# A change to a kernel

A Trainium2 kernel in raw Bass. Each change is traced through the code before it is run; then its result is given, and at the end why.

## The inputs

From the reference program:

~~~python
D_MODEL = 1024
BATCH = 1
SEQ = 256
DEPTH = 1
GRID_W = 64
D_MIX = D_MODEL
HEAD_DIM = 64
N_Q_HEADS = 8
N_KV_HEADS = 2
GQA_GROUP = N_Q_HEADS // N_KV_HEADS
ATTN_W = N_Q_HEADS * HEAD_DIM
KV_W = N_KV_HEADS * HEAD_DIM
LRU_W = D_MIX - ATTN_W
LRU_BLOCKS = 8
LRU_BW = LRU_W // LRU_BLOCKS
LRU_C = 8.0
CONV_W = 4
CONV_PAD_L = 2
ROPE_THETA = 10000.0
ROPE_HALF = HEAD_DIM // 2
Q_BLOCK = 128
N_EXPERTS = 32
TOP_K = 4
D_FF = D_MODEL
SWIGLU_ALPHA = 1.702
SWIGLU_LIMIT = 7.0
MOE_BLOCK = 256
NORM_EPS = 1e-5
IN_W = ATTN_W + 2 * KV_W + 2 * LRU_W
DEPTH_2 = 2
MEM_LEN = 256
N_EVEN = (DEPTH_2 + 1) // 2
N_ODD = DEPTH_2 // 2
EPS = 1e-6
A_HEADS = 4
A_WIDTH = D_MODEL // 2
HEAD_DIM_2 = A_WIDTH // A_HEADS
IDX_HEADS = 16
IDX_DIM = 64
TOPK_MAX = 256
ROPE_THETA_2 = 500000.0
POOL_WINDOWS = (2, 4, 8, 16)
B_WIDTH = D_MODEL - A_WIDTH
POOL_GROUP = B_WIDTH // len(POOL_WINDOWS)
AB_SIZES = (A_WIDTH, A_WIDTH, A_WIDTH, B_WIDTH, IDX_HEADS * IDX_DIM, IDX_HEADS, IDX_DIM)
C_HEADS = 4
def setup_inputs(seed=0):
    out = dict(first_inputs(seed))
    for name, value in second_inputs(seed + 1).items():
        if name != "x":
            out[name + "_2"] = value
    return out
def setup_inputs(seed=0):
    import zlib
    import numpy as np
    out = dict(_drawn_inputs(seed))
    spreads = {}
    factors = {'b_gate': 7.039,
     'b_up': 8.0,
     'b_down': 6.932,
     'norm_cross_2': 8.0,
     'norm_mem_2': 5.876,
     'a_q_norm_2': 8.0,
     'a_k_norm_2': 8.0,
     'conv_b_in_2': 5.544,
     'conv_dw_b_2': 3.117,
     'conv_ln_b_2': 6.406,
     'cross_q_norm_2': 8.0,
     'cross_k_norm_2': 8.0}
    for name, (base, spread) in spreads.items():
        noise = np.random.default_rng([zlib.crc32(name.encode()), seed]).standard_normal(out[name].shape)
        drawn = base * np.exp(spread * noise) if base else spread * noise
        out[name] = __import__('jax').numpy.asarray(drawn.astype(out[name].dtype))
    for name, factor in factors.items():
        out[name] = (out[name] * factor).astype(out[name].dtype)
    return out
~~~

## The kernel

This version passes the check below. Parts that the changes do not touch are left out, as marked.

~~~python
from contextlib import ExitStack
import numpy as np
import concourse.bass as bass
from concourse import mybir
F32 = mybir.dt.float32
I32 = mybir.dt.int32
ALU = mybir.AluOpType
ACT = mybir.ActivationFunctionType
AX = mybir.AxisListType.X
P = 128
T = 256
D = 1024
C = D // P
# ... lines 14 to 21 left out
TAPS = 31
# ... lines 23 to 33 left out
AT = {}
N_UNITS = 0
for _name, _n in PLAN:
    AT[_name] = N_UNITS
# ... lines 38 to 52 left out
VECS = [("norm1", 8), ("norm2", 8), ("final", 8), ("mix0", 8), ("mix1", 8), ("cross0", 8), ("cross1", 8),
        ("mem0", 8), ("mem1", 8), ("ffn0", 8), ("ffn1", 8), ("gq", 1), ("gk", 1), ("conv_w", 16),
        ("conv_b", 4), ("lru_b", 16), ("lam", 8), ("attn_g", 4), ("lru_g", 4), ("aq", 1), ("ak", 1),
        ("pool_scale", 4), ("cin_b", 16), ("dw", 8 * TAPS), ("dw_b", 8), ("ln_g", 8), ("ln_b", 8),
# ... lines 57 to 62 left out
TABLES = [("cos1", T), ("sin1", T), ("cos2", T), ("sin2", T), ("cos3", T), ("sin3", T), ("rot1", P),
          ("rot2", P), ("rot3", P), ("ident", P), ("ones", P), ("heads", P), ("before", P), ("iota", T),
# ... lines 65 to 81 left out
class Chain:
    def __init__(self, eng, sem, offset=0):
        self.eng, self.sem, self.offset, self.n = eng, sem, offset, 0
    def mark(self, ins):
        ins.then_inc(self.sem, 1)
        self.n += 1
    def settle(self):
        self.eng.wait_ge(self.sem, self.offset + self.n)
    def link(self, ins):
        self.mark(ins)
        self.settle()
def build(nc, x, mem, stream, vecs, tables, moe_b, b_down, w_router, b_router, mem_kv, out):
    with ExitStack() as ctx:
# ... lines 95 to 101 left out
        xg = sb("xg", [P, C, T])
# ... lines 103 to 130 left out
        PS = [ctx.enter_context(nc.psum_tensor(f"bank{i}", [P, 512], F32)) for i in range(8)]
        def V(name, i=0, n=1):
            return vec[:, VAT[name] + i:VAT[name] + i + n]
        def tb(name):
            return tab[:, TAT[name]:TAT[name] + dict(TABLES)[name]]
        def reg(a, *shape, rows=P):
            n = int(np.prod(shape))
            v = B[0:rows, a:a + n]
            if len(shape) == 2:
                return v.rearrange("p (a b) -> p a b", a=shape[0])
            if len(shape) == 3:
                return v.rearrange("p (a b c) -> p a b c", a=shape[0], b=shape[1])
            return v
        def two(bank):
            return PS[bank][:, :].rearrange("p (a t) -> p a t", a=2)
# ... lines 146 to 204 left out
        def held(i, a):
            return ring[:, HELD + i, :].rearrange("p (a b) -> p a b", a=a)
        memT = held(0, 8)
        kst = [held(1, 8), ckn[1]]
        vst = [held(2, 2), cvt[1]]
        memn = held(3, 8)
        fh = [reg(512 * s, 2, T) for s in range(2)]
        fs = [reg(1024 + 512 * s, 2, T) for s in range(2)]
        hp = reg(0, 8, 286)
# ... lines 214 to 224 stand in the diff
        names = """x_loaded consts_loaded router_loaded mem_loaded bd_loaded pads_ready units_done
            sq_ready stat_mm std_ready xn_ready res_ready dve_chain act_chain
            xg_ready ssum_ready rb_ready un_ready down_mm
            lam_exp lx_ready xc_ready qraw_ready qsq_ready vk_ready lgate_ready hstat_mm hstd_ready rot_mm
            qn_ready lru_mm lru_ev lgsq_ready m_ready mult_ready lru_ready
            score_mm nmax_ready exp_done probs_ready pT_mm pT_ready o_mm o_ready
            osq_ready ostat_mm ostd_ready mixed_ready cv_mm
            rout_mm lg_ready gex_ready mask_ready cnt_mm flag_ready tok_mm tok_ready
            gt_mm gt_ready moe_mm xmoe_ready
            iq_ready iqrot_mm iqrot_read iqn_ready iw_ready iscore_mm relu_ready relu_used
# ... lines 235 to 241 stand in the diff
            y_zero wscat_mm chain chain2
            g_mm g_ready u_mm u_ready tg_mm tu_mm sig_in sig_ready h_ready""".split()
        M = {n: sem(f"moe_{n}") for n in moe_sem_names}
        def nth(n, w):
            return 2 * n + (w + 1)
        block = ctx.enter_context(nc.Block())
        @block.sync
        def _(sp):
            for dst, src in ((vec, vecs), (xT, x)):
                sp.dma_start(dst[:], src).then_inc(S["x_loaded"], 16)
            sp.dma_start(tab[:, TAT["ident"]:TAT["ones"] + P], tables[:, TAT["ident"]:TAT["ones"] + P])\
                .then_inc(S["x_loaded"], 16)
            for u in range(HELD):
                if u == 2:
                    for lo, hi in ((0, TAT["ident"]), (TAT["ones"] + P, NT)):
# ... lines 257 to 283 left out
        def _(pool):
# ... lines 285 to 287 left out
            pool.wait_ge(S["cv_ready"], 4)
            pool.dma_start(mem_kv[1], ring[:, HELD + 2, :]).then_inc(S["v_spilled"], 16)
            pool.wait_ge(S["memn_ready"], 16)
            pool.dma_start(mem_kv[2].rearrange("p (a t) -> p a t", a=8), xg[:, :, :]).then_inc(S["mem_back"], 16)
# ... lines 292 to 308 left out
            pool.memset(hp[:, :, 0:30], 0.0).then_inc(S["pads_ready"], 1)
# ... lines 310 to 312 left out
            pool.dma_start(xg[:, :, :], mem_kv[2].rearrange("p (a t) -> p a t", a=8)).then_inc(S["mem_back"], 16)
        @block.tensor
        def _(pe):
# ... lines 316 to 319 left out
            def stationary(u, dst, rhs, ready=None, after=None):
                await_unit(u)
                for m in range(2):
                    for k in range(C):
                        if ready is not None and m == 0:
                            pe.wait_ge(ready[0], ready[1] + k // ready[2] + 1)
                        mm = pe.matmul(dst[:, m, :], tile(u, m * C + k), rhs[:, k, :], start=(k == 0),
                                       stop=(k == C - 1))
                        if after is not None and (m, k) in after:
                            after[m, k]()
                mm.then_inc(S["units_done"], 1)
# ... lines 331 to 334 left out
            def stat(n):
                pe.wait_ge(S["ssum_ready"], n + 1)
                for b in range(2):
                    for c in range(2):
                        mm = pe.matmul(PS[stat_bank(n)][:, b:b + 1], sq[:, c, b * P:(b + 1) * P], tb("ones")[:, 0:1],
                                       start=(c == 0), stop=(c == 1))
                if n == 2:
                    for b in range(2):
                        mm = pe.matmul(PS[stat_bank(n)][:, 2 + b:3 + b], un[:, 0, b * P:(b + 1) * P],
                                       tb("ones")[:, 0:1], start=True, stop=True)
                mm.then_inc(S["stat_mm"], 1)
            def spread(n):
                pe.wait_ge(S["std_ready"], DEVS[n] + (4 if n == 2 else 2))
                for bank, src in ((4, nst), (7, nst2)) if n == 2 else ((stat_bank(n), nst),):
                    for b in range(2):
                        mm = pe.matmul(PS[bank][:, b * P:(b + 1) * P], src[:, b:b + 1].broadcast_to((P, P)),
                                       tb("ident"), start=True, stop=True)
                mm.then_inc(S["stat_mm"], 1)
            def first_unit(n, u, dst):
                stationary(u, dst, xg, gained(n), {(0, 7): lambda: stat(n), (1, 6): lambda: spread(n)})
            def output_linear(first, rhs, ready=None, fill=None):
                for j in range(4):
                    stationary(first + j, two(j), rhs, ready if j == 0 else None)
                    if fill and j == 0:
                        fill()
            def part_linear(u, bank, rhs, ks, opens, ready):
                if opens:
                    await_unit(u)
                for m in range(2):
                    for k in ks:
                        if m == 0 and ready:
                            pe.wait_ge(ready[0], ready[1] + k)
                        mm = pe.matmul(two(bank)[:, m, :], tile(u, m * C + k), rhs[:, k, :],
                                       start=(opens and m == 0 and k == ks[0]),
                                       stop=(not opens and k == ks[-1]), skip_group_check=True)
                if not opens:
                    mm.then_inc(S["units_done"], 1)
            def heads(first, count, score, output, fill=None, fill_sum=None):
# ... lines 373 to 376 left out
                def outputs(a):
# ... lines 378 to 381 left out
                    for kb in range(2):
                        for b in range(2):
                            mm = pe.transpose(bank[:, kb, b * P:(b + 1) * P],
                                              prob[:, a % 2, b, kb * P:(kb + 1) * P], tb("ident"))
# ... lines 386 to 401 left out
            stationary(AT["lru_x"], two(0), xg, gained(0))
            stat(0)
            stationary(AT["lru_x"] + 1, two(1), xg, None, {(0, 7): lambda: spread(0)})
# ... lines 405 to 445 left out
            def values(l, i, bank):
                b, hf = i // 2, i % 2
                for k in range(C):
                    u = AT[f"cv{l}"] + k // 2
                    if i == 0:
                        await_unit(u)
                        if l == 0:
                            pe.wait_ge(S["memn_ready"], k + 1)
                    at = D * (k % 2) + 512 * hf
                    mm = pe.matmul(PS[bank][:, :], (memn, xg)[l][:, k, b * P:(b + 1) * P],
                                   ring[:, slot_of(u), at:at + 512], start=(k == 0), stop=(k == C - 1))
                    if i == 3 and k % 2:
                        mm.then_inc(S["units_done"], 1)
                    elif k == C - 1:
                        mm.then_inc(S["cv_mm"], 1)
# ... lines 461 to 469 left out
            def memory_fill(a):
                if a < 2:
                    pe.wait_ge(S["cv_ready"], a + 1)
# ... lines 473 to 475 left out
                elif a == 6:
                    pe.wait_ge(S["cv_ready"], 4)
# ... lines 478 to 483 left out
            def memory_key(j):
                if j == 0:
                    pe.wait_ge(S["cv_ready"], 3)
# ... lines 487 to 731 left out
            def turn_index(i, bank, rhs):
# ... lines 733 to 738 left out
                pe.matmul(dst, tb("rot3"), rhs, start=True, stop=True).then_inc(S["iqrot_mm"], 1)
            def index_pair(j):
                return iqr[:, 2 * j:2 * j + 2, :]
            stationary(AT["iqa"], two(0), xg, gained(2), {(0, 7): lambda: stat(2)})
            stationary(AT["iqa"] + 1, two(1), xg, None, {(0, 1): lambda: spread(2)})
# ... lines 744 to 756 left out
            stationary(AT["iqb"], two(2), xn)
            turn_index(2, 6, tv[:, 0, 0:T])
            stationary(AT["iqb"] + 1, two(3), xn)
            turn_index(3, 7, index_pair(2))
            turn_index(4, 6, index_pair(3))
            def index_scores(p):
# ... lines 763 to 765 left out
                for b in range(2):
                    keys = (b + 1) * P
                    for h in (2 * p, 2 * p + 1):
                        rows = slice(IDX * (h % 2), IDX * (h % 2 + 1))
# ... lines 770 to 773 left out
            for j in range(4):
                if j >= 2:
                    pe.wait_ge(S["dqk_ready"], j - 1)
                stationary((AT["dq"] + j), two(2 + j % 2), xn)
# ... lines 778 to 782 left out
                pe.matmul(PS[4][:, :], tb("ones"), tsq[:, j % 2, :], start=True, stop=True)\
                    .then_inc(S["dstat_mm"], 1)
                pe.wait_ge(S["dqk_ready"], j + 1)
                pe.matmul(two(5), tb("rot2"), dqk[:, 2 * j:2 * j + 2, :], start=True, stop=True)\
                    .then_inc(S["drot_mm"], 1)
            pe.wait_ge(S["relu_ready"], 16)
            for j in range(2):
                stationary(AT["u"] + j, two(j), xn)
# ... lines 791 to 830 left out
            def cross(l):
                cq, c_o = AT[f"cq{l}"], AT[f"co{l}"]
                for j in range(4):
# ... lines 834 to 837 left out
                    else:
                        stationary(cq + j, two(j % 2), xn, normed(cross_norm(l)) if j == 1 else None)
# ... lines 840 to 844 left out
                else:
                    pe.wait_ge(S["kn_ready"], 4)
                    pe.wait_ge(S["cv_ready"], 8)
# ... lines 848 to 865 left out
            def head_sum(p):
                pe.wait_ge(S["cqsq_ready"], p + 1)
                for b in range(2):
                    at = T + 2 * (p % 4) + b
                    for c in range(2):
                        mm = pe.matmul(PS[5][:, at:at + 1], tsq[:, p % 2, c * T + b * P:c * T + (b + 1) * P],
                                       tb("ones")[:, 0:1], start=(c == 0), stop=(c == 1))
                mm.then_inc(S["cqstat_mm"], 1)
            def ffn(l):
                first, n = AT[f"ffn{l}"], cross_norm(l) + 1
                at = [first]
                for g in range(NG):
                    for kind in range(2):
                        bank = 4 + 2 * (g % 2) + kind
                        if g >= 2:
                            pe.wait_ge(S["f_h"], NG * l + g - 1)
                        if g == kind == 0:
                            first_unit(n, at[0], two(bank))
                        else:
                            stationary(at[0], two(bank), xn, normed(n) if g == 0 else None)
# ... lines 886 to 889 left out
            def down(l, g, at):
# ... lines 891 to 893 left out
                pe.wait_ge(S["f_h"], NG * l + g + 1)
                for m in range(C):
                    for kk in range(2):
                        mm = pe.matmul(PS[m // 2][:, (m % 2) * T:(m % 2 + 1) * T], tile(u, kk * C + m),
                                       fh[g % 2][:, kk, :], start=(g == 0 and kk == 0 and m % 2 == 0),
                                       stop=(g == NG - 1 and kk == 1), skip_group_check=True)
                    if g == NG - 1 and m % 2 and m < C - 1:
                        mm.then_inc(S["down_mm"], 1)
                mm.then_inc(S["units_done"], 1)
            cross(0)
            ffn(0)
            for j in range(8):
                if j >= 4:
                    pe.wait_ge(S["hp_ready"], j - 3)
                if j == 0:
# ... lines 909 to 958 stand in the diff
                key_scales(1, 1, 7)
            output_linear(AT["conv_out"], yc, (S["yc_ready"], 0, 1), spread_keys_again)
            cross(1)
            ffn(1)
            assert AT["ffn1"] + 3 * NG == N_UNITS
        @block.scalar
        def _(act):
            chain = Chain(act, S["act_chain"])
            def f(out_, in_, fn, **kw):
                return act.activation(out_, in_, fn, **kw)
# ... lines 969 to 976 left out
            def deviation(n, eps):
                act.wait_ge(S["stat_mm"], STATS[n] + 1)
                f(nst[:, :], PS[stat_bank(n)][:, 0:2], ACT.Sqrt, scale=1.0 / D, bias=V(eps)).then_inc(S["std_ready"], 1)
            def copy_spread(n):
                act.wait_ge(S["stat_mm"], STATS[n] + 2)
                f(rb[:, :], PS[7 if n == 2 else stat_bank(n)][:, 0:T], ACT.Copy).then_inc(S["rb_ready"], 1)
# ... lines 983 to 989 left out
            def heads(first, count, scale, src, evacuate, fill=None, fill_sum=None):
                def exps(a):
# ... lines 992 to 995 left out
                    for b in range(2):
                        at = 2 * (a % 4) + b
                        e_ = f(prob[:, a % 2, b, :], src(a)[:, b, :], ACT.Exp,
                               scale=rq[:, at:at + 1] if scale is rq else scale,
                               bias=small[:, 2 * (a % 2) + b:2 * (a % 2) + b + 1],
# ... lines 1001 to 1003 left out
                for a in range(first, first + count):
# ... lines 1005 to 1011 left out
                    f(pT[:, a % 2, :, :], two(6 + a % 2), ACT.Copy).then_inc(S["pT_ready"], 1)
# ... lines 1013 to 1019 left out
            chain.mark(f(small[:, 16:24], small[:, 16:24], ACT.Exp))
# ... lines 1021 to 1024 left out
            f(rmem, PS[7][:, 0:T], ACT.Sqrt, scale=1.0 / D, bias=V("eps6")).then_inc(S["mstd_ready"], 1)
            for j in range(2):
                act.wait_ge(S["units_done"], AT["q"] + j + 1)
                f(tsq[:, j, :], PS[2 + j][:, :], ACT.Square).then_inc(S["qsq_ready"], 1)
                f(qg[:, 2 * j:2 * j + 2, :], two(2 + j), ACT.Identity, scale=V("gq"))\
                    .then_inc(S["qraw_ready"], 1)
            for n in range(8):
# ... lines 1032 to 1036 left out
                for c in range(2):
                    ch = 2 * j + c
                    last = f((ii if kind else rr)[:, 4 * d + ch, :], two(GATE_BANKS[n])[:, c, :], ACT.Sigmoid,
                             bias=V("lru_b", 8 * kind + 4 * d + ch))
                last.then_inc(S["lru_ev"], 1)
            for j in range(2):
                act.wait_ge(S["hstat_mm"], j + 1)
                f(hstd[j], PS[6 + j][:, :], ACT.Sqrt, scale=1.0 / 64, bias=V("eps6")).then_inc(S["hstd_ready"], 1)
            for j in range(2):
                act.wait_ge(S["units_done"], AT["lru_gate"] + j + 1)
                f(lgate[:, 2 * j:2 * j + 2, :], two(j), ACT.Copy).then_inc(S["lgate_ready"], 1)
            act.wait_ge(S["units_done"], AT["kv"] + 1)
            f(tsq[:, 0, 0:T], PS[5][:, 0:T], ACT.Square).then_inc(S["qsq_ready"], 1)
            f(vt1[:, :, :], PS[5][:, T:2 * T].rearrange("p (a b) -> p a b", a=2), ACT.Copy)
            f(qg[:, 4, :], PS[5][:, 0:T], ACT.Identity, scale=V("gk")).then_inc(S["vk_ready"], 1)
            act.wait_ge(S["rot_mm"], 3)
            f(hstd[2], PS[4][:, 0:T], ACT.Sqrt, scale=1.0 / 64, bias=V("eps6")).then_inc(S["hstd_ready"], 1)
            act.wait_ge(S["lam_exp"], 2)
            act.wait_ge(S["lru_ev"], 8)
            for n in range(8):
                f(th[:, n, :], rr[:, n, :], ACT.Tanh, scale=small[:, 24 + n:25 + n])
            chain.mark(f(gtmp[:, :, :], lgate[:, :, :], ACT.Square))
            chain.settle()
            for n in range(8):
                last = f(rr[:, n, :], rr[:, n, :], ACT.Exp, scale=small[:, 8 + n:9 + n])
            last.then_inc(S["lgsq_ready"], 1)
            def copy_values(l, i, bank):
                if i < 3:
                    act.wait_ge(S["cv_mm"], 3 * l + i + 1)
                else:
                    act.wait_ge(S["units_done"], AT[f"cv{l}"] + 4)
                f(vst[l][:, i // 2, 512 * (i % 2):512 * (i % 2) + 512], PS[bank][:, :], ACT.Copy)\
                    .then_inc(S["cv_ready"], 1)
            def key_chunk(l, j, bank):
                act.wait_ge(S["units_done"], AT[f"ck{l}"] + j + 1)
                if 4 * l + j >= 2:
                    act.wait_ge(S["ksum_mm"], 4 * l + j - 1)
                f(tsq[:, j % 2, :], PS[bank][:, :], ACT.Square).then_inc(S["cksq_ready"], 1)
                for c in range(2):
                    last = f(kst[l][:, 2 * j + c, :], two(bank)[:, c, :], ACT.Identity, scale=V(f"ckg{l}", c))
                last.then_inc(S["ck_raw"], 1)
            def key_sum(j, bank):
                act.wait_ge(S["ksum_mm"], j + 1)
                chain.mark(f(ksum[:, 2 * j:2 * j + 2], PS[bank][:, T:T + 2], ACT.Copy))
            def group_deviation(g, bank):
                act.wait_ge(S["ostat_mm"], 2 - g)
                f(std[:, T * g:T * (g + 1)], bank[:, 0:T], ACT.Sqrt, scale=1.0 / 512, bias=V("eps5"))\
                    .then_inc(S["ostd_ready"], 1)
            def memory_fill(a):
                if a < 2:
                    copy_values(0, a + 2, a)
                elif a < 6:
                    key_chunk(0, a - 2, 0)
# ... lines 1090 to 1092 left out
                if a == 6:
                    group_deviation(1, PS[1])
                    chain.settle()
                    f(ksum[:, 0:8], ksum[:, 0:8], ACT.Sqrt, scale=1.0 / T, bias=V("eps6")).then_inc(S["kstd_ready"], 1)
# ... lines 1097 to 1099 left out
            for i in range(2):
                copy_values(0, i, i)
# ... lines 1102 to 1104 left out
            f(gtmp[:, :, :], gtmp[:, :, :], ACT.Sigmoid, scale=2.0 * float(np.sqrt(2.0 / np.pi)))\
                .then_inc(S["mult_ready"], 1)
            heads(0, 8, 0.125, lambda a: two(2 + a % 2),
                  lambda a, bank: f(at1[64 * (a // 4):64 * (a // 4) + 64, a % 4, :],
                                    bank[64 * (a // 4):64 * (a // 4) + 64, 0, :], ACT.Copy),
# ... lines 1110 to 1117 left out
            for g in range(4):
                act.wait_ge(S["tok_mm"], g + 1)
                f(xtok[:, g // 2, 512 * (g % 2):512 * (g % 2) + 512], PS[6 + g % 2][:, :], ACT.Identity,
                  scale=nst[:, g // 2:g // 2 + 1])\
                    .then_inc(S["tok_ready"], 1)
            act.wait_ge(S["lg_ready"], 2)
            for tk in range(2):
                last = f(exr[:, tk, :], lg[:, tk, 0:E], ACT.Exp, bias=gs[:, tk:tk + 1])
            last.then_inc(S["gex_ready"], 1)
            act.wait_ge(S["gt_mm"], 1)
            f(GT[:, :], PS[4][0:E, 0:T], ACT.Copy).then_inc(S["gt_ready"], 1)
            def copy_picked(n, w):
                act.wait_ge(M["xa_mm"], nth(n, w))
                f(xgt, PS[4][:, :], ACT.Copy).then_inc(M["xgt_ready"], 1)
            def copy_xs(n):
                act.wait_ge(M["xs_mm"], nth(n, 0))
                f(xs[:, :, :], PS[5][:, :].rearrange("p (c n) -> p c n", c=4), ACT.Copy).then_inc(M["xs_ready"], 1)
            def widen_xs(n):
                act.wait_ge(M["xs_ready"], nth(n, 0))
                f(xw[:, 0:4, 0:NARROW], xs[:, :, 0:NARROW], ACT.Copy)
                f(xw[:, 4:8, NARROW:WIDE], xs[:, :, NARROW:WIDE], ACT.Copy)
                act.wait_ge(M["xs_mm"], nth(n, 1))
                pb = PS[5][:, :].rearrange("p (c n) -> p c n", c=4)
                f(xw[:, 4:8, 0:NARROW], pb[:, :, 0:NARROW], ACT.Copy)
                f(xw[:, 0:4, NARROW:WIDE], pb[:, :, NARROW:WIDE], ACT.Copy).then_inc(M["xs_ready"], 1)
            def selected(n):
                act.wait_ge(M["selT_mm"], n + 1)
                f(selgT, PS[7][:, 0:T], ACT.Copy).then_inc(M["selT_ready"], 1)
            def halves(n, w):
                for kind in range(2):
                    name, dst = (("g", gA), ("u", uA))[kind]
                    act.wait_ge(M[f"{name}_mm"], nth(n, w))
                    f(dst[w], PS[4 + kind][:, :], ACT.Copy).then_inc(M[f"{name}_ready"], 1)
                act.wait_ge(M["sig_in"], nth(n, w))
                f(sg, ge, ACT.Sigmoid, scale=1.702).then_inc(M["sig_ready"], 1)
            def act_pass(n, wide):
                f(small[:, 24:25], V("eps6"), ACT.Sigmoid)
                if wide:
                    copy_picked(n, 1)
                    widen_xs(n)
                    halves(n, 0)
                    halves(n, 1)
                else:
# ... lines 1161 to 1163 left out
                    halves(n, 0)
# ... lines 1165 to 1169 left out
                if wide:
                    f(yS[:, 0:512], PS[6][:, :], ACT.Copy)
                    f(yS[:, 512:D], PS[7][:, :], ACT.Copy).then_inc(M["y_ready"], 1)
                else:
                    f(yS[:, 0:512], PS[6][:, :], ACT.Copy).then_inc(M["y_ready"], 1)
# ... lines 1175 to 1192 left out
            for j in range(4):
                act.wait_ge(S["moe_mm"], j + 1)
                f(xT[:, 2 * j:2 * j + 2, :], two(j), ACT.Copy).then_inc(S["xmoe_ready"], 1)
# ... lines 1196 to 1198 left out
            f(nst2[:, :], nst2[:, :], ACT.Sqrt, scale=1.0 / D, bias=V("eps6")).then_inc(S["std_ready"], 1)
# ... lines 1200 to 1202 left out
            f(tv[:, 0, 0:T], PS[5][:, 0:T], ACT.Copy).then_inc(S["iq_ready"], 1)
            f(iw[:, :, :], PS[5][:, T:T + 32].rearrange("p (a b) -> p a b", a=2), ACT.Copy, scale=1.0 / 32)\
                .then_inc(S["iw_ready"], 1)
            for j in range(2):
                act.wait_ge(S["units_done"], AT["iqb"] + j + 1)
                f(iqr[:, 4 + 2 * j:6 + 2 * j, :], two(2 + j), ACT.Copy).then_inc(S["iq_ready"], 1)
# ... lines 1209 to 1215 left out
            for j in range(4):
# ... lines 1217 to 1222 left out
                f(dqk[:, 2 * j:2 * j + 2, :], two(2 + j % 2), ACT.Identity, scale=V("aq" if j < 2 else "ak"))\
# ... lines 1224 to 1229 left out
                f(std[:, :], PS[4][:, :], ACT.Sqrt, scale=1.0 / P, bias=V("eps6")).then_inc(S["dstd_ready"], 1)
            for j in range(2):
                act.wait_ge(S["units_done"], AT["u"] + j + 1)
                f(up[:, 2 * j:2 * j + 2, 16:272], two(j), ACT.Copy).then_inc(S["u_ready"], 1)
            act.wait_ge(S["units_done"], AT["dv"] + 2)
            for b in range(2):
                f(dv[:, b, :], PS[6 + b][:, :], ACT.Copy).then_inc(S["dv_ready"], 1)
            act.wait_ge(S["relu_used"], 16)
            act.wait_ge(S["units_done"], AT["pool"] + 1)
            for g in range(4):
                f(mix[:, 4 + g, :], two(g // 2)[:, g % 2, :], ACT.Identity, scale=V("pool_scale", g))\
                    .then_inc(S["pool_mix"], 1)
            heads(8, 4, 1.0, lambda a: tv[:, a % 2, :].rearrange("p (b t) -> p b t", b=2),
                  lambda a, bank: f(mix[:, a - 8, :], bank[:, 0, :], ACT.Copy))
            def cross(l):
                for j in range(4):
# ... lines 1246 to 1255 left out
                    for c in range(2):
                        last = f(cqn[l][:, 2 * j + c, :], src[:, c, :], ACT.Identity,
                                 scale=V(f"cqg{l}", c))
                    last.then_inc(S["cq_raw"], 1)
                act.wait_ge(S["cqstat_mm"], 4 * l + 4)
                f(rq[:, :], PS[5][:, T:T + 8], ACT.Sqrt, scale=1.0 / T, bias=V("eps6")).then_inc(S["cqstd_ready"], 1)
                heads(12 + 4 * l, 4, rq, lambda a: two(2 + a % 2),
                      lambda a, bank: f(co[l][:, 2 * ((a - 12) % 4):2 * ((a - 12) % 4) + 2, :], bank, ACT.Copy))
            def ffn(l):
                for g in range(NG):
                    if g == 0:
                        await_first(cross_norm(l) + 1)
                    else:
                        act.wait_ge(S["units_done"], AT[f"ffn{l}"] + ffn_gate_unit(g) + 1)
                    f(fs[g % 2][:, :, :], two(4 + 2 * (g % 2)) if g else un[:, :, :], ACT.Sigmoid)\
                        .then_inc(S["f_sig"], 1)
            norm(3)
            cross(0)
# ... lines 1274 to 1290 stand in the diff
                    act.wait_ge(S["units_done"], AT["conv_in"] + j + 1)
                if j >= 2:
# ... lines 1293 to 1311 stand in the diff
            act.wait_ge(S["lnsum_mm"], 2)
            f(std[:, 0:T], PS[1][:, 0:T], ACT.Sqrt, scale=1.0 / D, bias=V("eps6")).then_inc(S["lnstd_ready"], 1)
            act.wait_ge(S["ksum_mm"], 8)
            f(ksum[:, 8:16], PS[5][:, 0:8], ACT.Sqrt, scale=1.0 / T, bias=V("eps6")).then_inc(S["kstd_ready"], 1)
# ... lines 1316 to 1323 stand in the diff
            ffn(1)
        @block.vector
        def _(dve):
            chain = Chain(dve, S["dve_chain"])
            link, mark, settle = chain.link, chain.mark, chain.settle
            tt, ts, stt = dve.tensor_tensor, dve.tensor_scalar, dve.scalar_tensor_tensor
            def gains(n, j, gain):
                if n == 0:
                    dve.wait_ge(S["x_loaded"], 48)
# ... lines 1333 to 1336 left out
                for c in (2 * j, 2 * j + 1):
                    g = gfm[:, c:c + 1] if n == 2 else V(gain, c)
                    ts(xg[:, c, :], xT[:, c, :], g, None, ALU.mult).then_inc(S["xg_ready"], 1)
            def add_squares(n, j):
                dve.wait_ge(S["sq_ready"], 4 * n + j + 1)
                settle()
# ... lines 1343 to 1348 left out
                if j:
                    o = tt(sq[:, 0:2, :], sq[:, 0:2, :], sq[:, 2 * j:2 * j + 2, :], ALU.add)
                    if j < 3:
                        mark(o)
# ... lines 1353 to 1358 left out
            def normalize(n):
                dve.wait_ge(S["xg_ready"], C * n + C)
                dve.wait_ge(S["rb_ready"], SCALED[n] + 1)
                for j in range(4):
                    tt(xn[:, 2 * j:2 * j + 2, :], xg[:, 2 * j:2 * j + 2, :], over(rb[:, :], 2), ALU.mult)\
# ... lines 1364 to 1377 left out
            def heads(first, count, scale, between=None, sparse=False):
                def maxima(a):
# ... lines 1380 to 1385 left out
                    if sparse:
                        src = tv[:, a % 2, :].rearrange("p (b t) -> p b t", b=2)
                        link(stt(src, bank, scale, pen[:, :, :], ALU.mult, ALU.add))
# ... lines 1389 to 1391 left out
                    if scale is rq:
                        at = 2 * (a % 4)
                        stt(nmax, mx[:, :], -1.0, rq[:, at:at + 2], ALU.mult, ALU.mult).then_inc(S["nmax_ready"], 1)
                    else:
                        ts(nmax, mx[:, :], -1.0 if sparse else -scale, None, ALU.mult).then_inc(S["nmax_ready"], 1)
# ... lines 1397 to 1416 left out
            mark(tt(gfm[:, :], V("final", 0, C), V("mix0", 0, C), ALU.mult))
            mark(tt(gf2[:, :], V("final", 0, C), V("final", 0, C), ALU.mult))
            ea, rate_n, rate_p = small[:, 16:24], small[:, 8:16], small[:, 24:32]
            link(ts(rate_n, V("lam", 0, 8), -1.0, None, ALU.mult))
            ts(ea, V("lam", 0, 8), 0.0, None, ALU.max)
# ... lines 1422 to 1443 left out
            for c in range(4):
                dve.wait_ge(S["lx_ready"], c // 2 + 1)
                link(ts(xc[:, c, :], lxp[:, c, 0:T], V("conv_w", 4 * c), V("conv_b", c), ALU.mult, ALU.add))
                for t in range(1, 4):
                    o = stt(xc[:, c, :], lxp[:, c, t:t + T], V("conv_w", 4 * c + t), xc[:, c, :],
# ... lines 1449 to 1452 left out
            def rotated(src, rot, n, dst, cos, sin):
                link(tt(tv[:, 0, 0:n * T].rearrange("p (a t) -> p a t", a=n), src, over(tb(cos), n), ALU.mult))
                link(tt(tv[:, 1, 0:n * T].rearrange("p (a t) -> p a t", a=n), rot, over(tb(sin), n), ALU.mult))
# ... lines 1456 to 1460 left out
            def memory(l):
                for k in range(C):
                    stt((memn, xg)[l][:, k, :], memT[:, k, :], V(f"mem{l}", k), rmem, ALU.mult, ALU.mult)\
# ... lines 1464 to 1479 left out
            mark(tt(kz[0:64, 0, :], qg[0:64, 4, :], rinv[0:64, 0:T], ALU.mult))
# ... lines 1481 to 1589 left out
            def swiglu(n, e, w, wide, step):
                shape = "p (k c h) -> p k c h"
                mb = mbias[:, bass.ds(e * 16, 16)].rearrange(shape, k=2, c=4)
                bias = [mb[:, kind, :, w:w + 1] if wide else mb[:, kind, :, :] for kind in range(2)]
# ... lines 1594 to 1633 left out
            with dve.If(most < WIDE + 1):
                first = Chain(dve, M["chain"])
# ... lines 1636 to 1644 left out
            with dve.Else():
                first = Chain(dve, M["chain"])
# ... lines 1647 to 1666 left out
            for k in range(C):
                mark(stt(xT[:, k, :], xT[:, k, :], V("final", k), PS[4][:, 0:T], ALU.mult, ALU.mult))
            settle()
            def index_rotary(i, j, bank):
# ... lines 1671 to 1675 left out
                link(tt(iqt[:, :, :], pair, over(tb("cos3"), 2), ALU.mult))
                tt(turned, two(bank), over(tb("sin3"), 2), ALU.mult).then_inc(S["iqrot_read"], 1)
# ... lines 1678 to 1683 left out
            link(tt(iqt[:, 0, :], tv[:, 0, 0:T], tb("cos3"), ALU.mult))
            tt(iqt[:, 1, :], PS[6][:, 0:T], tb("sin3"), ALU.mult).then_inc(S["iqrot_read"], 1)
# ... lines 1686 to 1712 left out
            far = tb("far").rearrange("p (b t) -> p b t", b=2)
            mark(dve.memset(sc[:, 0, P:T], FAR))
            for b in range(2):
                keys = (b + 1) * P
                mark(tt(sc[:, b, 0:keys], sc[:, b, 0:keys], far[:, b, 0:keys], ALU.add))
            settle()
            for rnd in range(ROUNDS):
                for b in range(2):
                    mark(dve.max(m8b[:, b, :], sc[:, b, 0:(b + 1) * P]))
                settle()
                for b in range(2):
                    seen = sc[:, b, 0:(b + 1) * P]
                    mark(dve.match_replace(seen, m8b[:, b, :], seen, TAKEN))
                settle()
            link(ts(pen[:, :, :], sc[:, :, :], 0.5 * (FAR + TAKEN), 1.0e30, ALU.is_le, ALU.mult))
            link(stt(pen[:, :, :], pen[:, :, :], -1.0e30, tb("far").rearrange("p (b t) -> p b t", b=2),
# ... lines 1729 to 1734 left out
            rc = tb("rcount").rearrange("p (g t) -> p g t", g=4)
            for g in range(4):
                w = w2 if g % 2 else w1
                mark(tt(iqt[:, 0, 16 * g:16 * g + 16], w[:, g, 16:32], rc[:, g, :], ALU.mult))
                link(stt(iqt[:, 1, :], w[:, g, 16:272], 0.5 ** (g + 1), up[:, g, 16:272], ALU.mult, ALU.subtract))
                mark(dve.tensor_copy(w1[:, g, 16:256], iqt[:, 1, 16:256]))
# ... lines 1741 to 1753 left out
            def ffn(l):
                for g in range(NG):
                    n = NG * l + g
                    dve.wait_ge(S["f_sig"], n + 1)
# ... lines 1758 to 1760 left out
                    tt(fh[g % 2][:, :, :], ub, fs[g % 2][:, :, :], ALU.mult).then_inc(S["f_h"], 1)
# ... lines 1762 to 1771 left out
            cross(0)
            ffn(0)
            norm(5, "mix1", AT["conv_in"], 0)
            dve.wait_ge(S["pads_ready"], 8)
            def gated(j):
                dve.wait_ge(S["conv_sig"], j + 1)
                stt(hp[:, j, 30:30 + T], two(j % 4)[:, 0, :] if j else un[:, 0, :], V("cin_b", j), csg[:, j % 2, :], ALU.add, ALU.mult)\
                    .then_inc(S["hp_ready"], 1)
            gated(0)
# ... lines 1781 to 1787 stand in the diff
                        if t == 0:
                            dve.wait_ge(S["hp_ready"], c + 1)
                            mark(ts(hc[:, c, :], hp[:, c, 0:T], w, V("dw_b", c), ALU.mult, ALU.add))
                        else:
                            dve.wait_ge(S["dve_chain"], last[c])
                            o = stt(hc[:, c, :], hp[:, c, t:t + T], w, hc[:, c, :], ALU.mult, ALU.add)
                            if t < TAPS - 1:
                                mark(o)
                            else:
                                o.then_inc(S["hc_dve"], 1)
                        last[c] = chain.n
                        steps += 1
                        if steps % 16 == 0 and gates < C:
                            gated(gates)
# ... lines 1802 to 1809 stand in the diff
                tt(pair, pair, over(rinv[:, 0:T], 2), ALU.subtract).then_inc(S["lnd_ready"], 1)
            dve.wait_ge(S["lnstd_ready"], 1)
            link(dve.reciprocal(rinv[:, 0:T], std[:, 0:T]))
            for c in range(C):
                stt(hc[:, c, :], hc[:, c, :], V("ln_g", c), rinv[:, 0:T], ALU.mult, ALU.mult)\
                    .then_inc(S["lnz_ready"], 1)
            for c in range(C):
                dve.wait_ge(S["lnsig_ready"], c + 1)
                stt(yc[:, c, :], hc[:, c, :], V("ln_b", c), sq[:, c, :], ALU.add, ALU.mult)\
# ... lines 1819 to 1834 left out
def lay_out_stream(a):
# ... lines 1836 to 1844 left out
    for kind, name in enumerate(("lru_wa", "lru_wi")):
        for d in range(2):
            for c in range(4):
                for h in range(2):
                    r = slice(64 * h, 64 * h + 64)
# ... lines 1850 to 1854 left out
    for e in range(E):
        for i, name in enumerate(("w_gate", "w_up", "w_down")):
# ... lines 1857 to 1887 left out
def lay_out_vectors(a):
# ... lines 1889 to 1891 left out
    for name, value in (("norm1", a["norm1_g"][0]), ("norm2", a["norm2_g"][0]), ("final", a["final_g"]),
# ... lines 1893 to 1903 left out
                        ("dw_b", a["conv_dw_b_2"][0]), ("ln_g", a["conv_ln_g_2"][0]),
# ... lines 1905 to 1909 left out
    put("dw", a["conv_dw_w_2"][0].reshape(TAPS, C, P).transpose(2, 1, 0).reshape(P, C * TAPS))
# ... lines 1911 to 1913 left out
def rotary(heads_at, half, inv, positions):
    cos, sin, rot = np.ones((P, T), np.float32), np.zeros((P, T), np.float32), np.zeros((P, P), np.float32)
# ... lines 1916 to 1924 left out
def lay_out_tables():
# ... lines 1926 to 1933 left out
    for n, (cos, sin, rot) in enumerate((rotary((0, 32, 64, 96), 16, axial, (tok // 64, tok % 64) * 2),
# ... lines 1935 to 1940 left out
    put("ident", np.eye(P, dtype=f))
    put("ones", np.ones((P, P), f))
# ... lines 1943 to 1978 left out
~~~

## The check

Each version is built for the chip and then run in the instruction-level simulator with its race detector on. The run must end, and the outputs must be finite and agree with the reference within bounds. A version can fail by a data race, a semaphore race, a deadlock, NaN or inf, wrong values, a read of memory that it has not written, or a refusal by the build. The simulator fills memory that was never written with NaN and refuses most reads of bytes that still belong to an earlier tile. The race detector takes semaphore waits and drains, with what follows from them, as order. Queue order serves between TensorE's matmuls and transposes, except in the row-tile case below; on another engine it does not order a compute instruction's write after an earlier compute instruction's read, whatever the distance. It also counts as data races, when nothing orders them, two engines on one PSUM bank and 32-partition quadrant, reads included; two matmuls from different row tiles of one tiling mode into one bank and quadrant; and two Pool instructions in which different Q7 cores both read or both write the same 16 partitions, the cores being counted from each operand's start partition. A wait on an engine's compute instruction covers its earlier compute instructions. Most reads of SBUF or PSUM bytes last written under another tensor's name are refused, padding included.

## Change 1, to the kernel above

~~~diff
--- before.py
+++ after.py
@@ -214,11 +214,6 @@
         hc = reg(2304, 8, T)
         yc = reg(4352, 8, T)
         csg = reg(6400, 2, T)
-        ON_PE = (7,)
-        NDIAG = 17
-        fold = reg(7000, 64)
-        diag = reg(7064, NDIAG, 64)
-        crossed = csg[:, 0, :]
         GATE_BANKS = (4, 5, 6, 7, 0, 1, 4, 5)
         hstd = [std[:, :], prob[:, 0, :, :].rearrange("p b t -> p (b t)"), prob[:, 1, 0, :]]
         landed = [sem(f"landed{s}") for s in range(RING)]
@@ -235,7 +230,7 @@
             dqk_ready dsq_ready dstat_mm dstd_ready drot_mm dqn_ready dv_ready u_ready pooled_ready pool_mix
             msq_ready mstat_mm mstd_ready memn_ready ck_raw cksq_ready kstd_ready krec_ready kb_mm kn_ready
             cv_ready k_spilled v_spilled kv_back mem_back ksum_mm cq_raw cqsq_ready cqstat_mm cqstd_ready
-            f_sig f_h conv_sig hp_ready diag_ready dwc_mm cross_ready hc_pe hc_dve lnsum_mm lnd_ready lnsq_ready
+            f_sig f_h conv_sig hp_ready diag_ready hc_dve lnsum_mm lnd_ready lnsq_ready
             lnstd_ready lnz_ready lnsig_ready yc_ready out_stored""".split()
         S = {n: sem(n) for n in names}
         moe_sem_names = """sel_ready selg_ready selT_mm selT_ready xa_mm xgt_ready xs_mm xs_ready y_mm y_ready
@@ -909,50 +904,31 @@
                     first_unit(5, AT["conv_in"], two(0))
                 else:
                     stationary(AT["conv_in"] + j, two(j % 4), xn, normed(5) if j == 1 else None)
-            c = ON_PE[0]
-            pe.wait_ge(S["hp_ready"], c + 1)
-            halves = slice(0, 64), slice(64, P)
-            for t in range(TAPS):
-                pe.wait_ge(S["diag_ready"], t + 1)
-                for h in range(2):
-                    mm = pe.matmul(PS[4 + t % 2][halves[(h + t) % 2], 0:T], diag[halves[h], t % NDIAG, :],
-                                   hp[halves[h], c, t:t + T], start=(t < 2), stop=(t == TAPS - 2),
-                                   skip_group_check=True)
-                mm.then_inc(S["dwc_mm"], 1)
-            def join_classes():
-                pe.wait_ge(S["cross_ready"], 1)
-                for h in range(2):
-                    mm = pe.matmul(PS[4][halves[h], 0:T], tb("ident")[:, halves[1 - h]], crossed,
-                                   start=False, stop=True, skip_group_check=True)
-                mm.then_inc(S["dwc_mm"], 1)
             pe.wait_ge(S["mem_back"], 32)
             for j in range(4):
                 if j >= 2:
                     pe.wait_ge(S["ck_raw"], 4 + j - 1)
-                stationary(AT["ck1"] + j, two(2 + j % 2), xg)
-                if j == 0:
-                    join_classes()
+                else:
+                    pe.wait_ge(S["hp_ready"], 5 + j)
+                stationary(AT["ck1"] + j, two(j % 2), xg)
                 if j:
                     key_sums(1, j - 1, 5, 2 * j - 2)
             key_sums(1, 3, 5, 6)
-            for i in range(2):
-                values(1, i, 6 + i)
-            for i, c in enumerate((0, 1, 2, 3) + ON_PE + (4, 5, 6)):
-                if c in ON_PE:
-                    pe.wait_ge(S["hc_pe"], ON_PE.index(c) + 1)
-                else:
-                    pe.wait_ge(S["hc_dve"], c + 1)
-                mm = pe.matmul(PS[0][:, 0:T], tb("ones"), hc[:, c, :], start=(i == 0), stop=(i == C - 1))
+            for i in range(3):
+                if i == 2:
+                    pe.wait_ge(S["cv_ready"], 4 + 1)
+                values(1, i, 6 + i % 2)
+            for c in range(C):
+                pe.wait_ge(S["hc_dve"], c + 1)
+                mm = pe.matmul(PS[0][:, 0:T], tb("ones"), hc[:, c, :], start=(c == 0), stop=(c == C - 1))
             mm.then_inc(S["lnsum_mm"], 1)
-            pe.wait_ge(S["cv_ready"], 4 + 1)
-            values(1, 2, 6)
+            pe.wait_ge(S["cv_ready"], 4 + 2)
+            values(1, 3, 7)
             for j in range(4):
                 pe.wait_ge(S["lnsq_ready"], j + 1)
                 for c in (2 * j, 2 * j + 1):
                     mm = pe.matmul(PS[1][:, 0:T], tb("ones"), sq[:, c, :], start=(c == 0), stop=(c == C - 1))
             mm.then_inc(S["lnsum_mm"], 1)
-            pe.wait_ge(S["cv_ready"], 4 + 2)
-            values(1, 3, 7)
             def spread_keys_again():
                 pe.wait_ge(S["cv_ready"], 8)
                 key_scales(1, 0, 4)
@@ -1274,17 +1250,7 @@
             norm(4)
             ffn(0)
             norm(5)
-            for h in range(2):
-                chain.mark(f(fold[64 * h:64 * (h + 1), :], tb("ident")[64 * h:64 * (h + 1), 64 * h:64 * (h + 1)], ACT.Copy))
-            def tap(t):
-                f(diag[:, t % NDIAG, :], fold, ACT.Copy, scale=V("dw", ON_PE[0] * TAPS + t))\
-                    .then_inc(S["diag_ready"], 1)
             for j in range(8):
-                if j == 2:
-                    chain.settle()
-                for t in range(3 * j - 6, min(3 * j - 3, NDIAG)):
-                    if j >= 2:
-                        tap(t)
                 if j == 0:
                     await_first(5)
                 else:
@@ -1293,19 +1259,10 @@
                     act.wait_ge(S["hp_ready"], j - 1)
                 f(csg[:, j % 2, :], two(j % 4)[:, 1, :] if j else un[:, 1, :], ACT.Sigmoid, bias=V("cin_b", 8 + j))\
                     .then_inc(S["conv_sig"], 1)
-            for t in range(NDIAG, TAPS):
-                act.wait_ge(S["dwc_mm"], t - NDIAG + 1)
-                tap(t)
-            act.wait_ge(S["dwc_mm"], TAPS - 1)
-            act.wait_ge(S["hp_ready"], C)
-            f(crossed, PS[5][:, 0:T], ACT.Copy).then_inc(S["cross_ready"], 1)
-            key_chunk(1, 0, 2)
-            act.wait_ge(S["dwc_mm"], TAPS + 1)
-            f(hc[:, ON_PE[0], :], PS[4][:, 0:T], ACT.Identity, bias=V("dw_b", ON_PE[0])).then_inc(S["hc_pe"], 1)
-            for j in range(1, 4):
-                key_chunk(1, j, 2 + j % 2)
-            for i in range(2):
-                copy_values(1, i, 6 + i)
+            for j in range(4):
+                key_chunk(1, j, j % 2)
+            for i in range(3):
+                copy_values(1, i, 6 + i % 2)
             for j in range(4):
                 act.wait_ge(S["lnd_ready"], j + 1)
                 f(sq[:, 2 * j:2 * j + 2, :], hc[:, 2 * j:2 * j + 2, :], ACT.Square).then_inc(S["lnsq_ready"], 1)
@@ -1316,8 +1273,7 @@
             for c in range(C):
                 act.wait_ge(S["lnz_ready"], c + 1)
                 f(sq[:, c, :], hc[:, c, :], ACT.Sigmoid, bias=V("ln_b", c)).then_inc(S["lnsig_ready"], 1)
-            for i in range(2, 4):
-                copy_values(1, i, 6 + i % 2)
+            copy_values(1, 3, 7)
             norm(6)
             cross(1)
             norm(7)
@@ -1781,7 +1737,7 @@
             gated(1)
             steps, gates = 0, 2
             last = {}
-            for group in ((0, 1), (2, 3), (4, 5, 6)):
+            for group in ((0, 1), (2, 3), (4, 5), (6, 7)):
                 for t in range(TAPS):
                     for c in group:
                         w = V("dw", c * TAPS + t)
@@ -1802,8 +1758,7 @@
                             gates += 1
             assert gates == C
             dve.wait_ge(S["lnsum_mm"], 1)
-            dve.wait_ge(S["hc_dve"], 7)
-            dve.wait_ge(S["hc_pe"], 1)
+            dve.wait_ge(S["hc_dve"], 8)
             link(ts(rinv[:, 0:T], PS[0][:, 0:T], 1.0 / D, None, ALU.mult))
             for j in range(4):
                 pair = hc[:, 2 * j:2 * j + 2, :]
~~~

### Trace

1. Hunks in order.
 - Allocation: `ON_PE`, `NDIAG`, `fold`, `diag` and `crossed` go. `hc`, `yc` and `csg` keep their offsets.
 - Names: `dwc_mm`, `cross_ready` and `hc_pe` go; `diag_ready` stays.
 - TensorE: the diagonal convolution in banks 4/5 and `join_classes` go. `ck1` moves from banks 2/3 to 0/1 and gains waits `hp_ready` 5 + j for j < 2. `values(1, 2)` moves ahead of the layer-norm sum, `values(1, 3)` between the two sums. The sum waits on `hc_dve` for all 8 channels.
 - ScalarE: tap building, `crossed` and the `hc[7]` evacuation go. Key chunks read banks 0/1, three value copies come early, and the fourth stays late.
 - VectorE: groups become (0,1), (2,3), (4,5), (6,7); the sum waits for `hc_dve` 8.

2. Removed names. Printed uses of `fold`, `diag`, `crossed`, `hc_pe`, `dwc_mm`, `cross_ready` all lie in removed lines. `diag_ready` stays allocated with nobody incrementing or waiting. Nothing printed refers to a missing name.

3. Does each channel of `hc` get written once and counted correctly? At t=0, `ts(hc[:, c, :], hp[:, c, 0:T] ...)` starts the channel; taps 1 to 30 accumulate, and t=30 increments `hc_dve`. Group (0,1) gives counts 1, 2; (4,5) gives 5, 6; (6,7) gives 7, 8. TensorE waits `c + 1`, so c=0 waits 1 and c=7 waits 8, matching the completion order. The bias `dw_b` comes in at t=0 for channel 7, as the deleted Identity did. Each tap waits `last[c]`, set after that channel's preceding mark, so same-engine read-after-write is covered, which the Trainium skill's VectorE page requires. At t=30 `last[c]` receives the current `chain.n`, but the channel has no later tap.

4. Gate schedule. `gated(0)` and `gated(1)` run first. Steps 16, 32, 48, 64, 80, 96 run gates 2 to 7. Group (2,3) begins after step 62, when gates 2 and 3 are in; group (4,5) after 124 and (6,7) after 186, when all are in. `gates == C` holds, with 248 steps in all.

5. Bank 0: can `ck1` unit 0 overwrite a live gate? `conv_in` 4 occupies bank 0. VectorE reads its half in `gated(4)`, which increments `hp_ready` to 5, having waited `conv_sig` 5, which covers ScalarE's sigmoid read. TensorE waits `hp_ready` 5 + 0 = 5. Bank 1: `conv_in` 5, `gated(5)`, count 6; TensorE waits 6. Both match exactly. `conv_in` 6 and 7 in banks 2 and 3 are not touched by `ck1`, so `gated(6)` and `gated(7)` may still be reading them.

6. Reuse inside `ck1`. j=2 writes bank 0 again and waits `ck_raw` 4 + 1 = 5: four increments from l=0 plus `key_chunk(1, 0)`. j=3 writes bank 1 and waits 6. The increment is on the last Identity, after the Square, so both readers are covered. `tsq`: chunk j=2 waits `ksum_mm` 5, i.e. `key_sums(1, 0)`, the reader of `tsq[:, 0]`; j=3 waits 6. The first two chunks wait 3 and 4, reached for l=0.

7. Does the layer-norm sum in bank 0 collide with ScalarE still reading `ck1` unit 2 there? `PS[0][:, 0:T]` is written with waits on `hc_dve`, which says nothing of ScalarE. Earlier in TensorE's queue, however, stands `if i == 2: pe.wait_ge(S["cv_ready"], 4 + 1)`. The fifth `cv_ready` is `copy_values(1, 0)`, after all four `key_chunk` calls on ScalarE. A wait on it covers those reads of banks 0 and 1, so the bank 1 square sum is covered too.

8. Banks 6 and 7. Values 0 and 1 go to 6 and 7. Value 2 writes 6 after `cv_ready` 5, the copy of value 0. Value 3 writes 7 after `cv_ready` 6, the copy of value 1. ScalarE's copies wait `cv_mm` 4, 5, 6; `copy_values(1, 3, 7)` waits `units_done` at `AT["cv1"] + 4`, incremented by i=3. Final `cv_ready` is 8, as `spread_keys_again` expects before banks 4 and 7 get key scales.

9. Earlier readers of banks 4 to 7. `ffn(0)` used them; `down` waits the corresponding `f_h`, which VectorE gives after reading. The norm-5 spread is read before `xn` is produced, and `conv_in` 1 waits on normalized data. So dropping the old `hp_ready` 8 wait leaves no printed reader of bank 5, 6 or 7 open. Key sums occupy bank 5 columns 0 to 7, read by ScalarE after `ksum_mm` 8.

10. Is there a cycle? TensorE's wait for `hp_ready` 6 needs `gated(5)`, hence `conv_sig` 6, hence `conv_in` 5, already issued, and `hp_ready` 4 for `csg` reuse. ScalarE's j=7 sigmoid needs `hp_ready` 6 and `conv_in` 7, both ahead. `ck1` 2 needs chunk 0, which needs only `ck1` 0 and old sums. Value 2 needs copy 0, which follows chunk 3; chunk 3 needs `ck1` 3 and `ksum_mm` 6, issued earlier. The sum needs VectorE taps only, and VectorE waits `lnsum_mm` only after finishing them. ScalarE copies value 2 before waiting `lnd_ready`, and TensorE issued value 2 before the sum. Value 3 needs copy 1, which waits for nothing later. No cycle forms.

11. Layer-norm buffers. VectorE waits `lnsum_mm` 1, so TensorE's reads of `hc` precede the subtraction; `hc_dve` 8 covers its own final taps. ScalarE's sigmoid writes `sq` after `lnsum_mm` 2, past TensorE's square reads. `conv_out` reuses banks 0 and 1 behind `yc_ready`, which follows `lnstd_ready` and hence the bank 1 Sqrt.

12. Earlier writes to `kst[1]` and `vst[1]`. Chunks may start before gates 6 and 7 finish, and value 2 lands before the layer norm. The allocations of `ckn[1]` and `cvt[1]` are left out, so an alias cannot be checked; no printed line shows one. The `xg` contents come in under `mem_back` 32, unchanged, and values 0 to 3 all read them before `conv_out`.

13. The riskiest new access is the sum in bank 0 against chunk 2's read, closed by `pe.wait_ge(S["cv_ready"], 4 + 1)`; next is `ck1` over gates, closed by `hp_ready` 5 + j. Counts, banks and values agree, so a pass is expected, with the unseen aliases as the residual risk.

Verdict before the run: it passes the check (chance of passing: 90 in 100).

### Result

The version passed the check. It also gave the right result on a Trainium2 chip.

## Why change 1 passed

A near version failed with a data race:

~~~text
PsumBankConflict: PSUM bank conflict (core 0): PE WRITE(bank2) and the earlier Activation READ(bank2) both use PSUM bank 2, partitions 0-31, and nothing orders them: the earlier instruction is Activation instruction #552 and engine PE is only synchronized with Activation instructions through #549.
Prior Instruction I-4921 : ACT Activation wait:S[hp_ready]>=5 out=[dt.float32@B_set+6400:[[12560, 128], [1, 256]]] in=[dt.float32@bank2_set+256:[[512, 128], [1, 256]], dt.float32@vec_set+162:[[446, 128], [1, 1]], 1, 0] func=ActivationFunctionType.Sigmoid  update:S[conv_sig]++1
[cut]
~~~

From that version to this one:

~~~diff
--- before.py
+++ after.py
@@ -909,5 +909,7 @@
                 if j >= 2:
                     pe.wait_ge(S["ck_raw"], 4 + j - 1)
-                stationary(AT["ck1"] + j, two(2 + j % 2), xg)
+                else:
+                    pe.wait_ge(S["hp_ready"], 5 + j)
+                stationary(AT["ck1"] + j, two(j % 2), xg)
                 if j:
                     key_sums(1, j - 1, 5, 2 * j - 2)
@@ -1259,5 +1261,5 @@
                     .then_inc(S["conv_sig"], 1)
             for j in range(4):
-                key_chunk(1, j, 2 + j % 2)
+                key_chunk(1, j, j % 2)
             for i in range(3):
                 copy_values(1, i, 6 + i % 2)
~~~

The weak point is `ck1` writing PSUM banks just used by `conv_in`. The removed tap block carried `pe.wait_ge(S["hp_ready"], c + 1)` with c = 7, so all eight gates were finished before the old `ck1` touched banks 2 and 3. The new version writes banks 0 and 1, last held by `conv_in` 4 and 5, behind `pe.wait_ge(S["hp_ready"], 5 + j)`. Counts 5 and 6 come from `gated(4)` and `gated(5)`, each after its `conv_sig` wait, so both the ScalarE and VectorE reads are covered. Units 2 and 3 wait for `ck_raw` 5 and 6.

The near version wrote banks 2 and 3 with no wait on the reads of `conv_in` 6 and 7 for j = 0 and 1. Its message names a ScalarE Sigmoid with `hp_ready` >= 5 reading bank 2. Since the code waits `j - 1`, that is `conv_in` 6. The PE side is `ck1` unit 0, the first matmul into bank 2 after `conv_in` 6; unit 2 waits for `ck_raw` 5, which comes after that Sigmoid on ScalarE. The deciding rule, stated by the message and the PSUM page, is that two engines on one bank and quadrant need an order, reads included.

Later, the layer-norm sum reuses bank 0 behind `pe.wait_ge(S["cv_ready"], 4 + 1)`, and that copy follows all four `key_chunk` calls on ScalarE.

The trace in hindsight. The forecast was right. Step 5 decided it: counts 5 and 6 release banks 0 and 1, while `conv_in` 6 and 7 in banks 2 and 3 may still be read, which is exactly the near version's collision. Step 7 closed the second reuse through `cv_ready` 5. Step 9 leaned on left-out lines for `stat_bank` and the ends of `ffn`, and step 12 left the allocations of `ckn[1]` and `cvt[1]` open. The pass settles those doubts for the checker; the chip's right result is a separate report of one version.

To carry over. When a removed block held a semaphore wait, list the PSUM banks whose last readers it covered, and check that the next matmul into each bank waits for the last ScalarE or VectorE read of that same bank.
